# A change to a kernel

A Trainium2 kernel in Tile for eight cores. Each change is traced through the code before it is run; then its result is given, and at the end why.

## The inputs

From the reference program:

~~~python
D_MODEL = 1024
BATCH = 1
SEQ = 256
DEPTH = 2
PLE_DIM = 256
D_FF = 2752
M_HEADS = 4
M_HEAD_DIM = 256
M_WIDTH = M_HEADS * M_HEAD_DIM
M_CHUNK = 64
CONV_K = 4
A_Q_HEADS = 16
A_KV_HEADS = 4
A_HEAD_DIM = 64
A_GROUP = A_Q_HEADS // A_KV_HEADS
A_WIDTH = A_Q_HEADS * A_HEAD_DIM
A_KV_WIDTH = A_KV_HEADS * A_HEAD_DIM
WINDOW = 128
A_BLOCK = 128
EPS = 1e-6
N_IN = 4 * M_WIDTH + 2 * M_HEADS + A_WIDTH + 2 * A_KV_WIDTH + 2 * D_MODEL
kernel_name = "hybrid_mlstm_swa_macaron_ple"
_drawn_inputs = setup_float32
def setup_float32(seed: int = 0) -> dict:
    key = jax.random.key(0)
    ks = jax.random.split(key, 32)
    def w(k, fan_in, fan_out, scale=1.0):
        return jax.random.normal(k, (DEPTH, fan_in, fan_out), jnp.float32) * (scale * fan_in ** -0.5)
    def gain(k, n):
        return 1.0 + 0.05 * jax.random.normal(k, (DEPTH, n), jnp.float32)
    f_bias = jnp.linspace(3.0, 6.0, M_HEADS, dtype=jnp.float32)[None, :] + 0.1 * jax.random.normal(ks[10], (DEPTH, M_HEADS), jnp.float32)
    return {
        "x": jax.random.normal(ks[0], (BATCH, SEQ, D_MODEL), jnp.float32),
        "p": jax.random.normal(ks[1], (DEPTH, BATCH, SEQ, PLE_DIM), jnp.float32),
        "ffn1_norm": gain(ks[2], D_MODEL),
        "ffn1_w_gate": w(ks[3], D_MODEL, D_FF),
        "ffn1_w_up": w(ks[4], D_MODEL, D_FF),
        "ffn1_w_down": w(ks[5], D_FF, D_MODEL, 0.5),
        "mix_norm": gain(ks[6], D_MODEL),
        "w_in": w(ks[7], D_MODEL, N_IN),
        "m_conv_w": jax.random.normal(ks[8], (DEPTH, CONV_K, 2 * M_WIDTH), jnp.float32) * (CONV_K ** -0.5),
        "m_conv_b": 0.02 * jax.random.normal(ks[9], (DEPTH, 2 * M_WIDTH), jnp.float32),
        "m_igate_b": 0.1 * jax.random.normal(ks[11], (DEPTH, M_HEADS), jnp.float32),
        "m_fgate_b": f_bias,
        "m_out_norm": gain(ks[12], M_WIDTH),
        "a_q_norm": gain(ks[13], A_HEAD_DIM),
        "a_k_norm": gain(ks[14], A_HEAD_DIM),
        "a_sinks": 0.5 * jax.random.normal(ks[15], (DEPTH, A_Q_HEADS), jnp.float32),
        "w_branch_m": w(ks[16], M_WIDTH, D_MODEL),
        "w_branch_a": w(ks[17], A_WIDTH, D_MODEL),
        "w_out": w(ks[18], D_MODEL, D_MODEL, 0.5),
        "ffn2_norm": gain(ks[19], D_MODEL),
        "ffn2_w_gate": w(ks[20], D_MODEL, D_FF),
        "ffn2_w_up": w(ks[21], D_MODEL, D_FF),
        "ffn2_w_down": w(ks[22], D_FF, D_MODEL, 0.5),
        "ple_norm": gain(ks[23], D_MODEL),
        "ple_gate_w": w(ks[24], D_MODEL, D_MODEL),
        "ple_proj_w": w(ks[25], PLE_DIM, D_MODEL, 0.5),
    }
def setup_float32(seed=0):
    import zlib
    import numpy as np
    out = dict(_drawn_inputs(seed))
    spreads = {}
    factors = {'ffn1_norm': 3.786,
     'mix_norm': 3.174,
     'm_conv_b': 46.192,
     'm_igate_b': 200.0,
     'm_out_norm': 5.676,
     'a_q_norm': 8.0,
     'a_k_norm': 8.0,
     'a_sinks': 56.852,
     'ffn2_norm': 4.157,
     'ple_norm': 37.663}
    for name, (base, spread) in spreads.items():
        noise = np.random.default_rng([zlib.crc32(name.encode()), seed]).standard_normal(out[name].shape)
        drawn = base * np.exp(spread * noise) if base else spread * noise
        out[name] = __import__('jax').numpy.asarray(drawn.astype(out[name].dtype))
    for name, factor in factors.items():
        out[name] = (out[name] * factor).astype(out[name].dtype)
    return out
def setup_inputs():
    return {k: jnp.asarray(v).astype(jnp.bfloat16) for k, v in setup_float32(0).items()}
~~~

## The kernel

This version passes the check below. Parts that the changes do not touch are left out, as marked.

~~~python
import math
import concourse.bass as bass
from concourse import mybir
BF = mybir.dt.bfloat16
HF = mybir.dt.float16
F32 = mybir.dt.float32
AF = mybir.ActivationFunctionType
ALU = mybir.AluOpType
AX = mybir.AxisListType
GROUP = [list(range(8))]
ALL = ("core_a", "core_b", "hbm")
PAIR = ("core_a", "core_b")
P = 128
T = 256
KC = 8
EPS = 1e-6
HALF = (slice(0, 128), slice(128, 256))
def input_shard_spec():
    return {
        "ffn1_w_gate": (None, None, ALL),
        "ffn1_w_up": (None, None, ALL),
        "ffn1_w_down": (None, ALL, None),
# ... lines 23 to 37 left out
    }
def kernel(tc, ins, outs):
    nc = tc.nc
    pid = nc.sync.partition_id()
    head = nc.sync.snap(pid // 2)
# ... lines 43 to 50 left out
class Kernel:
    def __init__(self, tc, nc, ins, outs, pid, head, cp, wp, xp, kp, pp):
        self.tc, self.nc, self.ins, self.outs = tc, nc, ins, outs
        self.pid, self.head = pid, head
        self.cp, self.wp, self.xp, self.kp, self.pp = cp, wp, xp, kp, pp
    def const(self, name, shape, dt):
        return self.cp.tile(shape, dt, name=name, tag=name)
    def work(self, name, shape, dt, bufs=2):
        if name in ("it", "ft", "ab", "lf", "nm"):
            return self.kp.tile(shape, dt, name=name, tag="rowf", bufs=3)
        if name in ("am", "d2", "hm", "ma", "mm", "tp", "pls", "t1", "gz"):
            return self.kp.tile(shape, dt, name=name, tag="f32", bufs=4)
        if name in ("hb", "ho"):
            return self.kp.tile(shape, dt, name=name, tag={"hb": "hg", "ho": "sq"}[name], bufs=2)
        if name in ("aqk", "ar", "tg", "asq", "qn", "act", "hmb", "ha", "mg", "e2"):
            bufs = 1
        return self.kp.tile(shape, dt, name=name, tag=name, bufs=bufs)
    def psA(self, name, dt=F32, shape=None):
        return self.pp.tile(shape or [P, 512], dt, name=name, tag="A", bufs=4)
    def psB(self, name, dt=F32, shape=None):
        return self.pp.tile(shape or [P, 512], dt, name=name, tag="B", bufs=3)
    def psS(self, name, dt=F32, shape=None):
        return self.pp.tile(shape or [P, 512], dt, name=name, tag="S", bufs=1)
    def run(self):
        nc, tc = self.nc, self.tc
        self.h = self.const("hres", [P, T], F32)
        self.last = None
        self.load_x()
        self.plan()
        self.need("f1", 0)
        self.need("mixif", 0)
        self.need("mixaqk", 0)
        self.small_params()
        self.consts()
        self.pend = []
        self.sem_i = self.hi = self.ai = 0
        self.shared = {}
        with tc.collective(replica_groups=GROUP, shared_outs=self.exchange_tiles(), sems=54) as cc:
            self.cc = cc
            eng = mybir.EngineType
            guard = tc.manual_schedule(engines={eng.PE, eng.Activation, eng.DVE, eng.Pool})
# ... lines 92 to 99 left out
            guard.__exit__(None, None, None)
    def table(self, name):
        self.nc.scalar.preload_act_table_set({"silu": "silu_and_others", "ln": "natural_log_exp_and_others"}[name])
    def mm(self, *a, **k):
        self.last = self.nc.tensor.matmul(*a, **k)
        return self.last
    def warm(self, n):
        if n <= 0:
            return
        pw = self.psS("wm")
        for _ in range(n):
            self.nc.tensor.matmul(pw[:], self.wz[:, 0:P], self.wz[:], start=True, stop=True)
    def emit(self, gate):
        key, cost, fn = self.queue.pop(0)
        d = fn()
        if gate is not None:
            self.tc.add_manual_dep(d.ins, gate.ins.name, mybir.DependencyInfo(mybir.DependencyClass.Sync, mybir.DependencyReason.DATA), reason="weight load pacing")
        return cost
    def pump(self, us):
        self.credit = min(self.credit + us, 2.0)
        while self.queue and self.credit > 0.5 * self.queue[0][1]:
            self.credit -= self.emit(self.last)
    def need(self, nm, L):
        while any(q[0] == (nm, L) for q in self.queue):
            self.emit(self.last)
        return self.W[{"mix": "mix", "pps": "ple"}.get(nm[:3], nm), L]
    def plan(self):
        nc, ins = self.nc, self.ins
        pid, head = self.pid, self.head
        self.W, self.queue, self.credit = {}, [], 0.0
        W = self.W
        def lazy(key, name, shape, bufs=2):
            def get():
                d = W.setdefault(key, {})
                if name not in d:
                    d[name] = self.wtile(name, shape, bufs)
                return d[name]
            return get
        def add(key, cost, out, src):
            self.queue.append((key, cost, lambda: nc.sync.dma_start(out=out(), in_=src())))
        def ffn(L, nm, key):
            key = (key, L)
            wg, wu, wd = lazy(key, "wg", [P, KC, 344]), lazy(key, "wu", [P, KC, 344]), lazy(key, "wd", [P, 3, 1024])
# ... lines 143 to 149 left out
        def mix(L):
            key = ("mix", L)
            win = ins["w_in"]
            def sub(n):
                return ("mix" + n, L)
            def sl(s, t, c0, off, n, cost, ks=(0, 8)):
                add(sub(s), cost, lambda: t()[:, ks[0] : ks[1], c0 : c0 + n], lambda: win[L, :, bass.ds(off, n)].rearrange("(k p) f -> p k f", p=P)[:, ks[0] : ks[1], :])
            t = lazy(key, "wifr", [P, KC, 8])
            add(sub("if"), 0.45, lambda: t()[:], lambda: win[L, :, 4096:4104].rearrange("(k p) f -> p k f", p=P))
            aqk = lazy(key, "waqk", [P, KC, 256])
            sl("aqk", aqk, 0, pid * P + 4104, P, 1.4)
            sl("aqk", aqk, 128, head * 64 + 5128, 64, 0.8)
            v = lazy(key, "wv", [P, KC, 320])
            sl("v", v, 0, pid * P + 2048, P, 1.4)
            sl("v", v, 128, head * 512 + 2176 - pid * P, P, 1.4)
            sl("v", v, 256, head * 64 + 5384, 64, 0.8)
            qk = lazy(key, "wqk", [P, KC, 512])
            for o in range(2):
                for k in (0, 4):
                    sl("qk", qk, o * 256, head * 256 + o * 1024, 256, 0.73, (k, k + 4))
            g = lazy(key, "wgt", [P, KC, 384])
            sl("g", g, 0, pid * P + 3072, P, 1.4)
            b = lazy(key, "wb", [P, 3, KC, P])
            sl("g", g, 256, pid * P + 6664, P, 1.4)
            add(sub("b"), 1.4, lambda: b()[:, 1], lambda: ins["w_branch_a"][L].rearrange("(k p) f -> p k f", p=P))
            sl("g", g, 128, pid * P + 5640, P, 1.4)
            add(sub("b"), 1.4, lambda: b()[:, 0], lambda: ins["w_branch_m"][L].rearrange("(k p) f -> p k f", p=P))
            add(sub("b"), 1.4, lambda: b()[:, 2], lambda: ins["w_out"][L].rearrange("(k p) f -> p k f", p=P))
        def ple(L):
            key = ("ple", L)
            wg, wp, pn = lazy(key, "wpg", [P, KC, P]), lazy(key, "wpp", [P, 2, P]), lazy(key, "pn", [P, 2, T])
            kp = ("pps", L)
            add(kp, 0.4, lambda: pn()[:], lambda: ins["p"][L, 0].rearrange("(a p) f -> p a f", p=P))
            add(kp, 0.4, lambda: wp()[:], lambda: ins["ple_proj_w"][L].rearrange("(k p) f -> p k f", p=P))
            return lambda: add(key, 1.4, lambda: wg()[:], lambda: ins["ple_gate_w"][L].rearrange("(k p) f -> p k f", p=P))
        for L in range(2):
# ... lines 186 to 189 left out
            rest()
    def share(self, L, name, shape, dt, init=None, bufs=1):
        key = (L, name)
        if key not in self.shared:
            t = self.work(name, shape, dt, bufs=bufs)
            if init is not None:
                init(t)
            self.shared[key] = t
        return self.shared[key]
    def consts(self):
        nc = self.nc
        self.identf = self.const("identf", [P, P], F32)
# ... lines 202 to 211 left out
        self.inv_d = self.const("inv_d", [8, 1], BF)
# ... lines 213 to 217 left out
        self.nhalf = self.const("nhalf", [P, 2], F32)
        nc.vector.memset(self.nhalf[:], -0.5)
        self.epsc = self.const("epsc", [P, 1], F32)
        nc.vector.memset(self.epsc[:], EPS)
        self.inv8 = self.const("inv8", [8, P], BF)
# ... lines 223 to 229 left out
        self.onerow = self.const("onerow", [1, T], F32)
# ... lines 231 to 244 left out
    def exchange_tiles(self):
        xp = self.xp
        n = 3
        self.hT = [xp.tile([P, KC, T], HF, name=f"hT{i}", tag=f"hT{i}") for i in range(n)]
        self.st = [xp.tile([8, T], BF, name=f"st{i}", tag=f"st{i}") for i in range(n)]
        self.a2a = [xp.tile([P, KC, T], HF, name=f"a2a{i}", tag=f"a2a{i}") for i in range(2)]
        self.hmG = xp.tile([P, KC, T], HF, name="hmG", tag="hmG")
        self.haG = xp.tile([P, KC, T], HF, name="haG", tag="haG")
        self.mgG = xp.tile([P, KC, T], HF, name="mgG", tag="mgG")
        self.outG = xp.tile([P, 2, KC, P], BF, name="outG", tag="outG")
        return [t[:] for t in [*self.hT, *self.st, *self.a2a, self.hmG, self.haG, self.mgG, self.outG]]
    def sem(self):
        s = self.cc.sems[self.sem_i]
        self.sem_i += 1
        return s
    def gather(self, dst, src, pat="R p f -> S p R f", **kw):
        s = self.sem()
        kw = kw or {"repeat": pat}
        inc = self.cc.remote_dma_broadcast_einops(dst, src, remote_sem=s, **kw)
        self.cc.wait_inc(s, inc, acquire=[dst])
    def load_x(self):
        nc = self.nc
        x = self.ins["x"]
        self.xa = self.kp.tile([P, 2, 1024], BF, name="xa", tag="dn", bufs=1)
        for a in range(2):
            nc.sync.dma_start(out=self.xa[:, a, :], in_=x[0, a * P : (a + 1) * P, :])
        self.xo = self.const("xo", [P, 2, P], BF)
        self.prow = self.const("prow", [10, P], BF)
        self.frow = self.const("frow", [8, P], BF)
        ins = self.ins
        nc.scalar.dma_start(out=self.frow[:], in_=ins["ffn1_norm"][0].rearrange("(k p) -> k p", p=P))
        self.crow = self.const("crow", [10, 512], BF)
    def small_params(self):
        nc, ins = self.nc, self.ins
        nc.sync.dma_start(out=self.prow[0:2, :], in_=ins["ffn1_norm"][:, bass.ds(self.pid * P, P)])
        nc.sync.dma_start(out=self.xo[:], in_=ins["x"][0, :, bass.ds(self.pid * P, P)].rearrange("(a p) f -> p a f", p=P))
        for o in range(2):
            nc.sync.dma_start(out=self.crow[0:8, o * 256 : (o + 1) * 256], in_=ins["m_conv_w"][:, :, bass.ds(self.head * 256 + o * 1024, 256)].rearrange("l j c -> (l j) c"))
            nc.sync.dma_start(out=self.crow[8:10, o * 256 : (o + 1) * 256], in_=ins["m_conv_b"][:, bass.ds(self.head * 256 + o * 1024, 256)])
    def first_input(self):
        nc = self.nc
        xT = self.xT = self.hT[2]
        self.warm(7)
        self.gf = self.const("gf", [P, 8], F32)
        pw = self.psS("pgf", BF, [P, 8])
        nc.tensor.transpose(pw[:], self.frow[:], self.ident[0:8, 0:8])
        nc.vector.tensor_copy(self.gf[:], pw[:])
        self.xms = self.const("xms", [P, 2], F32)
        self.table("silu")
        junk = self.kp.tile([P, 1024], BF, name="junk", tag="sc", bufs=2)
        for a in range(2):
            nc.scalar.activation(junk[:], self.xa[:, a, :], AF.Square, scale=1.0 / 32, accum_out=self.xms[:, a : a + 1])
        self.param_loads()
        for half in range(2):
            pt = self.psA("xtp", BF, [P, 4, T])
            for a in range(2):
                for k in range(4):
                    kk = half * 4 + k
                    nc.tensor.transpose(pt[:, k, a * P : (a + 1) * P], self.xa[:, a, kk * P : (kk + 1) * P], self.ident[:])
            for k in range(4):
                kk = half * 4 + k
                nc.vector.tensor_scalar(xT[:, kk, :], pt[:, k, :], self.gf[:, kk : kk + 1], None, ALU.mult)
    def param_loads(self):
        nc, ins = self.nc, self.ins
# ... lines 309 to 318 left out
    def param_transposes(self):
        nc = self.nc
        nc.scalar.activation(self.arow[:, 64:128], self.arow[:, 0:64], AF.Copy)
        pw = self.psB("pgp", BF, [P, 16])
        nc.tensor.transpose(pw[:, 0:10], self.prow[:], self.ident[0:10, 0:10])
        nc.tensor.transpose(pw[:, 10:14], self.arow[:], self.ident[0:4, 0:4])
        pc = self.psB("pcw", BF, [P, 4, 16])
        for i in range(4):
            nc.tensor.transpose(pc[:, i, 0:10], self.crow[:, i * P : (i + 1) * P], self.ident[0:10, 0:10])
        pt = self.psB("pt", BF, [P, T])
        for a in range(2):
            nc.tensor.transpose(pt[:, a * P : (a + 1) * P], self.xo[:, a, :], self.ident[:])
        return pw, pc, pt
    def conv_params(self, pw, pc, pt):
        nc = self.nc
        self.gp = self.const("gp", [P, 10], F32)
        nc.vector.tensor_copy(self.gp[:], pw[:, 0:10])
        nc.vector.tensor_copy(self.h[:], pt[:])
        self.ga = self.const("ga", [P, 4], F32)
        nc.vector.tensor_copy(self.ga[:], pw[:, 10:14])
        self.cwp = self.const("cwp", [P, 4, 10], F32)
        nc.vector.tensor_copy(self.cwp[:], pc[:, :, 0:10])
        self.gph = self.const("gph", [P, 8], F32)
        nc.vector.tensor_scalar(self.gph[:], self.gp[:, 0:8], 0.5, None, ALU.mult)
        self.g_mo = self.const("g_mo", [P, 2], F32)
        nc.vector.tensor_scalar(self.g_mo[:], self.gp[:, 8:10], 0.5, None, ALU.mult)
        self.g_aqm = self.const("g_aqm", [P, 2, 2], F32)
        nc.vector.memset(self.g_aqm[:], 0.0)
        for e in range(2):
            es = slice(e * 64, (e + 1) * 64)
            nc.vector.tensor_copy(self.g_aqm[es, :, e], self.ga[es, 0:2])
        self.g_ak = self.ga[:, 2:4]
        self.sink = self.const("sink", [P, 4], F32)
        nc.vector.tensor_copy(self.sink[:], self.sinkb[:])
        self.sink8 = self.const("sink8", [P, 4], F32)
        nc.vector.tensor_scalar(self.sink8[:], self.sink[:], 8.0, None, ALU.mult)
        self.gb = self.const("gb", [1, 4], F32)
        nc.vector.tensor_copy(self.gb[:], self.gbb[:])
    def conv_diag(self, L):
        nc = self.nc
        dg = self.wp.tile([P, 4, 4, P], BF, name="dg", tag="dg", bufs=1)
        for i in range(4):
            for j in range(4):
                nc.vector.tensor_scalar(dg[:, i, j, :], self.ident[:], self.cwp[:, i, 4 * L + j : 4 * L + j + 1], None, ALU.mult)
        return dg
    def wtile(self, name, shape, bufs):
        return self.wp.tile(shape, BF, name=name, tag=name, bufs=bufs)
    def pre_h(self, gi):
        if gi is None:
            return None
        hgp = self.work("hgp", [P, T], F32, bufs=1)
        self.nc.vector.tensor_scalar(hgp[:], self.h[:], self.gp[:, gi : gi + 1], None, ALU.mult)
        return hgp
# ... lines 372 to 387 left out
        ps = self.psS("pst", F32, [1, P])
# ... lines 389 to 392 left out
    def defer(self, x, sq):
        self.pend.append((x, sq))
    def flush(self):
        for x, sq in self.pend:
            self.send_st(x, sq)
        self.pend = []
    def recv(self):
        i = (self.hi - 1) % 3
        return self.hT[i], self.st[i]
    def rstd_col(self, x, st):
        nc = self.nc
        rcol = self.work("rcol", [P, 1], F32, bufs=4)
        vc = self.work("vc", [P, 1], F32)
# ... lines 406 to 412 left out
        return rcol
    def rstd_row(self, x, rcol, R):
        pr = self.psS("pr", F32, [P, P])
        self.mm(pr[:], rcol[:].to_broadcast([P, P]), self.identf[:], start=True, stop=True)
        self.nc.scalar.activation(R[:, HALF[x]], pr[:], AF.Copy)
    def ffn(self, L, nm, gnext):
# ... lines 419 to 425 left out
        a2a = self.a2a[self.ai % 2]
        self.ai += 1
        act = self.work("act", [P, 3, T], HF)
        R = self.work("R", [P, T], F32, 1)
        def pgu(x, m, pg, slot, u):
            mw = 128 if m < 2 else 88
            wt = (wg, wu)[u]
            for k in range(KC):
                self.mm(pg[0:mw, slot, u, :], wt[:, k, m * P : m * P + mw], hT[:, k, HALF[x]], start=(k == 0), stop=(k == 7))
                if k == 0 and u == 0 and (x == 0 or (nm, L) != ("f1", 0)):
                    self.pump(0.0 if x + m == 0 else 1.6)
        def evict(x, m0, n, mw, pg):
            ts = HALF[x]
            rb = R[0:mw, ts][:, None, :].to_broadcast([mw, n, P])
            t1 = self.work("t1", [P, 2, P], F32)
            nc.vector.tensor_tensor(t1[0:mw, 0:n, :], pg[0:mw, 0:n, 0, :], rb, ALU.mult)
            sg = self.work("sg", [P, 2, P], HF)
            nc.scalar.activation(sg[0:mw, 0:n, :], t1[0:mw, 0:n, :], AF.Silu)
            t2 = self.work("t2", [P, 2, P], HF)
            nc.vector.tensor_tensor(t2[0:mw, 0:n, :], pg[0:mw, 0:n, 1, :], rb, ALU.mult)
            nc.vector.tensor_tensor(act[0:mw, m0 : m0 + n, ts], sg[0:mw, 0:n, :], t2[0:mw, 0:n, :], ALU.mult)
        for x in range(2):
# ... lines 448 to 455 left out
            evict(x, 0, 2, P, pg)
            pg = self.psB("pgu", F32, [P, 2, 2, P])
            pgu(x, 2, pg, 0, 0)
            pgu(x, 2, pg, 0, 1)
            evict(x, 2, 1, 88, pg)
        dn = self.work("dn", [P, 2, KC, P], HF, 1)
        for x in range(2):
            ts = HALF[x]
            pd = [self.psA(f"pd{i}", F32, [P, 4, P]) for i in range(2)]
            for m in range(3):
                mw = 128 if m < 2 else 88
                for c in range(KC):
                    self.mm(pd[c // 4][:, c % 4, :], wd[0:mw, m, c * P : (c + 1) * P], act[0:mw, m, ts], start=(m == 0 and c % 4 == 0), stop=(m == 2), skip_group_check=True)
            nc.vector.tensor_copy(dn[:, x, 0:4, :], pd[0][:])
# ... lines 470 to 474 left out
                else:
                    self.conv_params(*tr)
        hgp = self.pre_h(gnext)
        if nm == "f1":
            self.table("ln")
            self.prep_mix(L)
        self.warm(2)
        self.hop("po", lambda x, k: (self.ident[:], a2a[:, k, HALF[x]]), hgp, gnext)
    def hop(self, name, operands, hgp, gnext):
        sq = None
        for x in range(2):
            po = self.psB(name, F32, [P, P])
            for k in range(KC):
                lhs, rhs = operands(x, k)
                self.mm(po[:], lhs, rhs, start=(k == 0), stop=(k == 7))
            sq = self.send_h(x, po[:], hgp, gnext)
            if x == 0:
                self.warm(3)
                self.send_st(0, sq)
        self.defer(1, sq)
    def prep_mix(self, L):
        nc = self.nc
        self.need("mixif", L)
        w = self.need("mixaqk", L)
        w["if"] = self.wtile("wif", [P, KC, 33], 2)
        head = nc.gpsimd.snap(nc.gpsimd.partition_id() // 2)
        nc.gpsimd.memset(w["if"][:], 0.0)
        for i in range(2):
            nc.gpsimd.tensor_copy(w["if"][:, :, 32 * i : 32 * i + 1], w["wifr"][:, :, bass.ds(head + 4 * i, 1)])
        nc.gpsimd.tensor_copy(w["waqk"][:, :, 192:256], w["waqk"][:, :, 128:192])
    def mix(self, L, gnext):
        nc = self.nc
        hT, st = self.recv()
        w = self.need("mixaqk", L)
        Ls = slice(L, L + 1)
        W = lambda n, s, d, b=2: self.work(n, s, d, bufs=b)
        z = W("z", [P, 4, T + 3], HF, 1)
        nc.vector.memset(z[:, :, 0:3], 0.0)
        qk = W("qkT", [P, 4, T], HF, 1)
        v = W("vv", [P, 2, 320], HF, 1)
        kn = W("kn", [P, T], HF, 1)
        rB = W("rB", [1, T], F32, 1)
        rC = W("rC", [1, T], F32, 1)
        rG = W("rG", [1, T], F32, 1)
        cc = W("ccol", [P, 2], F32, 1)
        dg = self.conv_diag(L)
        hgp = self.pre_h(gnext)
        paq = self.psB("paq", F32, [P, 2, T])
        for x in range(2):
            for i in range(2):
                for k in range(KC):
                    self.mm(paq[:, i, HALF[x]], w["waqk"][:, k, i * P : (i + 1) * P], hT[:, k, HALF[x]], start=(k == 0), stop=(k == 7))
                    if k == 0:
                        self.pump(0.8)
                self.flush()
        asq = W("asq", [P, 2, T], BF)
        nc.scalar.activation(asq[:], paq[:], AF.Square)
        pR = self.psS("pR", F32, [P, T])
        self.mm(pR[:], self.inv8[:], st[:], start=True, stop=True)
        R = W("R", [P, T], F32, 1)
        nc.scalar.activation(R[:], pR[:], AF.Ln, bias=self.epsc[:])
        nc.scalar.activation(R[:], R[:], AF.Exp, scale=-0.5)
        pif = self.psB("pif", F32, [33, T])
        for k in range(KC):
            self.mm(pif[:], w["if"][:, k, :], hT[:, k, :], start=(k == 0), stop=(k == 7))
            if k == 0:
                self.pump(1.0)
        ift = W("ift", [33, T], F32, 1)
        nc.vector.tensor_tensor(ift[:], pif[:], R[0:33], ALU.mult)
        ft = W("ft", [1, T], F32)
        nc.vector.tensor_scalar(ft[:], ift[32:33, :], self.gb[:, 2 + L : 3 + L], None, ALU.add)
        pss = self.psA("pss", F32, [P, 2, T])
        for i in range(2):
            self.mm(pss[:, i, :], self.eps8[:], st[:], start=(i == 0), stop=False, skip_group_check=True)
        for i in range(2):
            self.mm(pss[:, i, :], self.blk[:], asq[:, i, :], start=False, stop=True, skip_group_check=True)
        pcol = self.psS("pcol", F32, [P, 2])
        for a in range(2):
            self.mm(pcol[:, a : a + 1], st[:, HALF[a]], self.inv_d[:], start=True, stop=True)
        ar = W("ar", [P, 2, T], F32)
        nc.scalar.activation(ar[:], pss[:], AF.Ln, bias=self.eps2[:])
        nc.scalar.activation(ar[:], ar[:], AF.Exp, scale=-0.5)
        ab = W("ab", [1, T], F32)
        nc.vector.scalar_tensor_tensor(ab[:], ft[:], -1.0, ft[:], ALU.mult, ALU.max)
        nc.scalar.activation(ab[:], ab[:], AF.Exp, scale=-1.0)
        nc.scalar.activation(ab[:], ab[:], AF.Ln, bias=1.0)
        rcol = W("rcol2", [P, 2], F32)
        nc.scalar.activation(rcol[:], pcol[:], AF.Ln, bias=self.epsc[:])
        nc.scalar.activation(rcol[:], rcol[:], AF.Exp, scale=-0.5)
        qn = W("qn", [P, 2, T], HF)
        nc.vector.scalar_tensor_tensor(kn[:], paq[:, 1, :], self.g_ak[:, Ls], ar[:, 1, :], ALU.mult, ALU.mult)
        for e in range(2):
            nc.vector.scalar_tensor_tensor(qn[:, e, :], paq[:, 0, :], self.g_aqm[:, L, e : e + 1], ar[:, 0, :], ALU.mult, ALU.mult)
        lf = W("lf", [1, T], F32)
        nc.vector.scalar_tensor_tensor(lf[:], ft[:], 0.0, ab[:], ALU.min, ALU.subtract)
        nc.vector.tensor_tensor_scan(rB[:], self.onerow[:], lf[:], 0.0, ALU.mult, ALU.add)
        self.need("mixv", L)
        for a in range(2):
            pv = self.psB("pv", F32, [P, 320])
            for k in range(KC):
                self.mm(pv[:], hT[:, k, HALF[a]], w["wv"][:, k, :], start=(k == 0), stop=(k == 7))
                if k == 0:
                    self.pump(2.0)
# ... lines 578 to 589 left out
        def soft(a):
            nk = a + 1
            psc = pscs[a]
            mx = W("mx", [P, 2], F32)
            nc.vector.tensor_reduce(mx[:], psc[:], AX.X, ALU.max)
            cols = slice(2 * L, 2 * L + 2)
            nc.vector.tensor_tensor(mx[:], mx[:], self.sink8[:, cols], ALU.max)
            nmx = W("nmx", [P, 2], F32)
            nc.vector.tensor_scalar(nmx[:], mx[:], -0.125, None, ALU.mult)
            es_ = W("es_", [P, 2], F32)
            nc.vector.tensor_tensor(es_[:], self.sink[:, cols], nmx[:], ALU.add)
            pe = W("pe", [P, 2, nk * P], F32)
            rs = W("rs", [P, 2], F32)
            for e in range(2):
                nc.scalar.activation(pe[:, e, :], psc[:, e, :], AF.Exp, bias=nmx[:, e : e + 1], scale=0.125, accum_out=rs[:, e : e + 1])
            nc.scalar.activation(es_[:], es_[:], AF.Exp)
            scs[a] = (nk, pe, rs, es_)
        pTs = {}
        def probs(a):
            nk, pe, rs, es_ = scs[a]
            nc.vector.tensor_tensor(rs[:], rs[:], es_[:], ALU.add)
            nc.vector.reciprocal(rs[:], rs[:])
            pb = W("pb", [P, 2, nk * P], HF)
            for e in range(2):
                nc.vector.tensor_scalar(pb[:, e, :], pe[:, e, :], rs[:, e : e + 1], None, ALU.mult)
            ptp = self.psS("ptp", HF, [P, 2, 2, P])
            for e in range(2):
                for n in range(nk):
                    nc.tensor.transpose(ptp[:, e, n, :], pb[:, e, n * P : (n + 1) * P], self.identh[:])
            pT = W("pT", [P, 2, 2, P], HF)
            nc.vector.tensor_copy(pT[:, :, 0:nk, :], ptp[:, :, 0:nk, :])
            pTs[a] = (nk, pT)
        pzs = {}
        def qmm(i):
            pz = pzs[i] = self.psB("pz", F32, [P, T])
            for k in range(KC):
                self.mm(pz[:], w["wqk"][:, k, i * P : (i + 1) * P], hT[:, k, :], start=(k == 0), stop=(k == 7))
                if k == 0:
                    self.pump(1.5)
        def zev(i):
            nc.vector.tensor_tensor(z[:, i, 3 : 3 + T], pzs[i][:], R[:], ALU.mult)
        gz = W("gz3", [P, 3, T], HF, 1)
        tg = W("tg", [P, 3, T], HF)
        def gmm(i):
            pg = self.psB("pg3", F32, [P, T])
            for k in range(KC):
                self.mm(pg[:], w["wgt"][:, k, i * P : (i + 1) * P], hT[:, k, :], start=(k == 0), stop=(k == 7))
                if k == 0 and i == 0:
                    self.pump(1.0)
            nc.vector.tensor_tensor(gz[:, i, :], pg[:], R[:], ALU.mult)
        self.need("mixqk", L)
        qmm(0)
        nc.vector.scalar_tensor_tensor(rC[:], ift[0:1, :], self.gb[:, Ls], rB[:], ALU.add, ALU.subtract)
        nc.vector.tensor_tensor_scan(rG[:], self.onerow[:], rC[:], 0.0, ALU.mult, ALU.max)
        soft(0)
        zev(0)
        soft(1)
        qmm(1)
        pG = self.psA("pG", F32, [P, 3, P])
        for i, a in enumerate((0, 1, 1)):
            self.mm(pG[:, i, :], self.mone[:], rG[:, HALF[a]], start=(i == 0), stop=(i == 1), skip_group_check=True)
        for i in (0, 2):
            self.mm(pG[:, i, :], self.ident[:], self.maskT[:], start=False, stop=True, skip_group_check=True)
        pc = self.psS("pc", F32, [P, 2])
        for a in range(2):
            self.mm(pc[:, a : a + 1], rC[:, HALF[a]], self.onerow[:, 0:1], start=True, stop=True)
        nc.vector.tensor_copy(cc[:], pc[:])
        am = W("am3", [P, 3, P], F32, 1)
        zev(1)
        nm = W("nm", [1, T], F32)
        nc.gpsimd.tensor_tensor(nm[:], rB[:], rG[:], ALU.add)
        nc.vector.tensor_scalar(nm[:], nm[:], -28.0, None, ALU.max)
        for i, a in enumerate((0, 0, 1)):
            nc.scalar.activation(am[:, i, :], pG[:, i, :], AF.Exp, bias=cc[:, a : a + 1])
        e2 = W("e2", [1, T], BF)
        nc.scalar.activation(e2[:], nm[:], AF.Exp, scale=-2.0, bias=self.lneps[:])
        self.table("silu")
        qmm(2)
        self.need("mixg", L)
        gmm(0)
        qmm(3)
        probs(0)
        zev(2)
        zev(3)
        for i in range(4):
            pcv = self.psB("pcv", F32, [P, T])
            for j in range(4):
                self.mm(pcv[:], dg[:, i, j, :], z[:, i, j : j + T], start=(j == 0), stop=(j == 3))
            self.pump(1.0)
            nc.scalar.activation(qk[:, i, :], pcv[:], AF.Silu, bias=self.cb(L, i))
        probs(1)
        Pms, hms, sqns, d2s = [], [], [], []
        for x in range(2):
            pS = self.psB("pS", F32, [P, 2, P])
            for j in range(x + 1):
                for d in range(2):
                    self.mm(pS[:, j, :], qk[:, 2 + d, HALF[j]], qk[:, d, HALF[x]], start=(d == 0), stop=(d == 1))
            Pm = W("Pm", [P, 2, P], HF)
            nc.vector.scalar_tensor_tensor(Pm[:, 0 : x + 1, :], pS[:, 0 : x + 1, :], 0.0625, am[:, x : 2 * x + 1, :], ALU.mult, ALU.mult)
            Pms.append(Pm)
        pha = self.psS("pha", F32, [P, T])
        for a in range(2):
            nk, pT = pTs[a]
            for e in range(2):
                for n in range(nk):
                    self.mm(pha[e * 64 : (e + 1) * 64, HALF[a]], v[:, n, 256:320], pT[:, e, n, :], start=(n == 0), stop=(n == nk - 1))
        ha = W("ha", [P, T], HF)
        nc.vector.tensor_copy(ha[:], pha[:])
        self.gather(self.haG[:], ha[:])
        nc.scalar.activation(tg[:, 0, :], gz[:, 0, :], AF.Tanh, scale=0.5)
        self.table("ln")
        nc.vector.tensor_scalar(tg[:, 0, :], tg[:, 0, :], 1.0, None, ALU.add)
        for x in range(2):
            Pm = Pms[x]
            pn = self.psA("pn", F32, [P, 3, P])
            for i in range(3):
                for j in range(x + 1):
# ... lines 707 to 718 left out
        for x in range(2):
# ... lines 720 to 726 left out
            nc.scalar.activation(d2[:], d2[:], AF.Ln)
            nc.scalar.activation(d2[:], d2[:], AF.Exp, scale=-0.5)
        for x in range(2):
            self.hm_out(x, hmb, hms[x], d2s[x])
        self.table("silu")
        gmm(2)
        gmm(1)
        nc.scalar.activation(tg[:, 1:3, :], gz[:, 1:3, :], AF.Tanh, scale=0.5)
        self.need("mixb", L)
        pa = self.psB("pa", F32, [P, T])
        for k in range(KC):
            self.mm(pa[:], w["wb"][:, 1, k, :], self.haG[:, k, :], start=(k == 0), stop=(k == 7))
# ... lines 739 to 753 left out
    def hm_out(self, x, hmb, hm1, d2):
        self.nc.vector.tensor_tensor(hmb[:, x, :], hm1[:], d2[:], ALU.mult)
        self.gather(self.hmG[:, :, HALF[x]], hmb[:, x, :])
    def cb(self, L, i):
        return self.cwp[:, i, 8 + L : 9 + L]
    def ple_proj(self, L):
        nc = self.nc
        w = self.need("pps", L)
        wp, pn = w["wpp"], w["pn"]
        pT = self.kp.tile([P, 2, T], BF, name="plT", tag="asq", bufs=1)
# ... lines 764 to 771 left out
        pls = self.pls = self.kp.tile([P, T], HF, name="plsb", tag="plsb", bufs=1)
        nc.vector.tensor_copy(pls[:], pl[:])
    def ple(self, L, gnext):
# ... lines 775 to 777 left out
        hT, st = self.recv()
        R = self.work("R", [P, T], F32, 1)
# ... lines 780 to 815 left out
~~~

## The check

Each version is built for the chip and then run in the instruction-level simulator with its race detector on. The run must end, and the outputs must be finite and agree with the reference within bounds. A version can fail by a data race, a semaphore race, a deadlock, NaN or inf, wrong values, a read of memory that it has not written, or a refusal by the build. The simulator fills memory that was never written with NaN and refuses most reads of bytes that still belong to an earlier tile. Tile gives a tile its slot at its first write; tiles of one tag take their slots in the order in which the code first writes them, while other ready work may be reordered; a deadlock over slots is found when the kernel is built.

## Change 1, to the kernel above

~~~diff
--- before.py
+++ after.py
@@ -75,6 +75,7 @@
         nc, tc = self.nc, self.tc
         self.h = self.const("hres", [P, T], F32)
         self.last = None
+        self.base = nc.tensor.snap(nc.tensor.partition_id() // 2 * 2)
         self.load_x()
         self.plan()
         self.need("f1", 0)
@@ -85,7 +86,7 @@
         self.pend = []
         self.sem_i = self.hi = self.ai = 0
         self.shared = {}
-        with tc.collective(replica_groups=GROUP, shared_outs=self.exchange_tiles(), sems=54) as cc:
+        with tc.collective(replica_groups=GROUP, shared_outs=self.exchange_tiles(), sems=56) as cc:
             self.cc = cc
             eng = mybir.EngineType
             guard = tc.manual_schedule(engines={eng.PE, eng.Activation, eng.DVE, eng.Pool})
@@ -159,16 +160,15 @@
             aqk = lazy(key, "waqk", [P, KC, 256])
             sl("aqk", aqk, 0, pid * P + 4104, P, 1.4)
             sl("aqk", aqk, 128, head * 64 + 5128, 64, 0.8)
+            qk = lazy(key, "wqk", [P, KC, 256])
+            for o in range(2):
+                sl("qk", qk, o * P, pid * P + o * 1024, P, 1.4)
+            g = lazy(key, "wgt", [P, KC, 384])
+            sl("o", g, 0, pid * P + 3072, P, 1.4)
             v = lazy(key, "wv", [P, KC, 320])
             sl("v", v, 0, pid * P + 2048, P, 1.4)
             sl("v", v, 128, head * 512 + 2176 - pid * P, P, 1.4)
             sl("v", v, 256, head * 64 + 5384, 64, 0.8)
-            qk = lazy(key, "wqk", [P, KC, 512])
-            for o in range(2):
-                for k in (0, 4):
-                    sl("qk", qk, o * 256, head * 256 + o * 1024, 256, 0.73, (k, k + 4))
-            g = lazy(key, "wgt", [P, KC, 384])
-            sl("g", g, 0, pid * P + 3072, P, 1.4)
             b = lazy(key, "wb", [P, 3, KC, P])
             sl("g", g, 256, pid * P + 6664, P, 1.4)
             add(sub("b"), 1.4, lambda: b()[:, 1], lambda: ins["w_branch_a"][L].rearrange("(k p) f -> p k f", p=P))
@@ -251,8 +251,9 @@
         self.hmG = xp.tile([P, KC, T], HF, name="hmG", tag="hmG")
         self.haG = xp.tile([P, KC, T], HF, name="haG", tag="haG")
         self.mgG = xp.tile([P, KC, T], HF, name="mgG", tag="mgG")
+        self.qkG = xp.tile([P, 8, 2, T], HF, name="qkG", tag="qkG")
         self.outG = xp.tile([P, 2, KC, P], BF, name="outG", tag="outG")
-        return [t[:] for t in [*self.hT, *self.st, *self.a2a, self.hmG, self.haG, self.mgG, self.outG]]
+        return [t[:] for t in [*self.hT, *self.st, *self.a2a, self.hmG, self.haG, self.mgG, self.qkG, self.outG]]
     def sem(self):
         s = self.cc.sems[self.sem_i]
         self.sem_i += 1
@@ -273,14 +274,14 @@
         self.frow = self.const("frow", [8, P], BF)
         ins = self.ins
         nc.scalar.dma_start(out=self.frow[:], in_=ins["ffn1_norm"][0].rearrange("(k p) -> k p", p=P))
-        self.crow = self.const("crow", [10, 512], BF)
+        self.crow = self.const("crow", [10, 2 * P], BF)
     def small_params(self):
         nc, ins = self.nc, self.ins
         nc.sync.dma_start(out=self.prow[0:2, :], in_=ins["ffn1_norm"][:, bass.ds(self.pid * P, P)])
         nc.sync.dma_start(out=self.xo[:], in_=ins["x"][0, :, bass.ds(self.pid * P, P)].rearrange("(a p) f -> p a f", p=P))
         for o in range(2):
-            nc.sync.dma_start(out=self.crow[0:8, o * 256 : (o + 1) * 256], in_=ins["m_conv_w"][:, :, bass.ds(self.head * 256 + o * 1024, 256)].rearrange("l j c -> (l j) c"))
-            nc.sync.dma_start(out=self.crow[8:10, o * 256 : (o + 1) * 256], in_=ins["m_conv_b"][:, bass.ds(self.head * 256 + o * 1024, 256)])
+            nc.sync.dma_start(out=self.crow[0:8, o * P : (o + 1) * P], in_=ins["m_conv_w"][:, :, bass.ds(self.pid * P + o * 1024, P)].rearrange("l j c -> (l j) c"))
+            nc.sync.dma_start(out=self.crow[8:10, o * P : (o + 1) * P], in_=ins["m_conv_b"][:, bass.ds(self.pid * P + o * 1024, P)])
     def first_input(self):
         nc = self.nc
         xT = self.xT = self.hT[2]
@@ -322,8 +323,8 @@
         pw = self.psB("pgp", BF, [P, 16])
         nc.tensor.transpose(pw[:, 0:10], self.prow[:], self.ident[0:10, 0:10])
         nc.tensor.transpose(pw[:, 10:14], self.arow[:], self.ident[0:4, 0:4])
-        pc = self.psB("pcw", BF, [P, 4, 16])
-        for i in range(4):
+        pc = self.psB("pcw", BF, [P, 2, 16])
+        for i in range(2):
             nc.tensor.transpose(pc[:, i, 0:10], self.crow[:, i * P : (i + 1) * P], self.ident[0:10, 0:10])
         pt = self.psB("pt", BF, [P, T])
         for a in range(2):
@@ -336,17 +337,12 @@
         nc.vector.tensor_copy(self.h[:], pt[:])
         self.ga = self.const("ga", [P, 4], F32)
         nc.vector.tensor_copy(self.ga[:], pw[:, 10:14])
-        self.cwp = self.const("cwp", [P, 4, 10], F32)
+        self.cwp = self.const("cwp", [P, 2, 10], F32)
         nc.vector.tensor_copy(self.cwp[:], pc[:, :, 0:10])
         self.gph = self.const("gph", [P, 8], F32)
         nc.vector.tensor_scalar(self.gph[:], self.gp[:, 0:8], 0.5, None, ALU.mult)
         self.g_mo = self.const("g_mo", [P, 2], F32)
         nc.vector.tensor_scalar(self.g_mo[:], self.gp[:, 8:10], 0.5, None, ALU.mult)
-        self.g_aqm = self.const("g_aqm", [P, 2, 2], F32)
-        nc.vector.memset(self.g_aqm[:], 0.0)
-        for e in range(2):
-            es = slice(e * 64, (e + 1) * 64)
-            nc.vector.tensor_copy(self.g_aqm[es, :, e], self.ga[es, 0:2])
         self.g_ak = self.ga[:, 2:4]
         self.sink = self.const("sink", [P, 4], F32)
         nc.vector.tensor_copy(self.sink[:], self.sinkb[:])
@@ -356,8 +352,8 @@
         nc.vector.tensor_copy(self.gb[:], self.gbb[:])
     def conv_diag(self, L):
         nc = self.nc
-        dg = self.wp.tile([P, 4, 4, P], BF, name="dg", tag="dg", bufs=1)
-        for i in range(4):
+        dg = self.wp.tile([P, 2, 4, P], BF, name="dg", tag="dg", bufs=1)
+        for i in range(2):
             for j in range(4):
                 nc.vector.tensor_scalar(dg[:, i, j, :], self.ident[:], self.cwp[:, i, 4 * L + j : 4 * L + j + 1], None, ALU.mult)
         return dg
@@ -459,6 +455,8 @@
             pgu(x, 2, pg, 0, 1)
             evict(x, 2, 1, 88, pg)
         dn = self.work("dn", [P, 2, KC, P], HF, 1)
+        if nm == "f1":
+            self.prep_mix(L)
         for x in range(2):
             ts = HALF[x]
             pd = [self.psA(f"pd{i}", F32, [P, 4, P]) for i in range(2)]
@@ -475,9 +473,6 @@
                 else:
                     self.conv_params(*tr)
         hgp = self.pre_h(gnext)
-        if nm == "f1":
-            self.table("ln")
-            self.prep_mix(L)
         self.warm(2)
         self.hop("po", lambda x, k: (self.ident[:], a2a[:, k, HALF[x]]), hgp, gnext)
     def hop(self, name, operands, hgp, gnext):
@@ -496,78 +491,103 @@
         nc = self.nc
         self.need("mixif", L)
         w = self.need("mixaqk", L)
-        w["if"] = self.wtile("wif", [P, KC, 33], 2)
         head = nc.gpsimd.snap(nc.gpsimd.partition_id() // 2)
-        nc.gpsimd.memset(w["if"][:], 0.0)
+        nc.gpsimd.memset(w["waqk"][:, :, 192:256], 0.0)
         for i in range(2):
-            nc.gpsimd.tensor_copy(w["if"][:, :, 32 * i : 32 * i + 1], w["wifr"][:, :, bass.ds(head + 4 * i, 1)])
-        nc.gpsimd.tensor_copy(w["waqk"][:, :, 192:256], w["waqk"][:, :, 128:192])
+            nc.gpsimd.tensor_copy(w["waqk"][:, :, 192 + 32 * i : 193 + 32 * i], w["wifr"][:, :, bass.ds(head + 4 * i, 1)])
     def mix(self, L, gnext):
         nc = self.nc
         hT, st = self.recv()
         w = self.need("mixaqk", L)
         Ls = slice(L, L + 1)
         W = lambda n, s, d, b=2: self.work(n, s, d, bufs=b)
-        z = W("z", [P, 4, T + 3], HF, 1)
+        z = W("z", [P, 2, T + 3], HF, 1)
         nc.vector.memset(z[:, :, 0:3], 0.0)
-        qk = W("qkT", [P, 4, T], HF, 1)
+        qk = W("qkT", [P, 2, T], HF, 1)
         v = W("vv", [P, 2, 320], HF, 1)
-        kn = W("kn", [P, T], HF, 1)
+        kn = W("kn", [64, T], HF, 1)
         rB = W("rB", [1, T], F32, 1)
         rC = W("rC", [1, T], F32, 1)
         rG = W("rG", [1, T], F32, 1)
         cc = W("ccol", [P, 2], F32, 1)
         dg = self.conv_diag(L)
         hgp = self.pre_h(gnext)
-        paq = self.psB("paq", F32, [P, 2, T])
+        gz = W("gz3", [P, 3, T], HF, 1)
+        tg = W("tg", [P, 3, T], HF)
+        def proj(ps, wt, c0):
+            for k in range(KC):
+                self.mm(ps, wt[:, k, c0 : c0 + P], hT[:, k, :], start=(k == 0), stop=(k == 7))
+        def gmm(i):
+            pg = self.psB("pg3", F32, [P, T])
+            proj(pg[:], w["wgt"], i * P)
+            nc.vector.tensor_tensor(gz[:, i, :], pg[:], R[:], ALU.mult)
+        self.need("mixqk", L)
+        pzs = [self.psB("pz", F32, [P, T]) for i in range(2)]
         for x in range(2):
             for i in range(2):
                 for k in range(KC):
-                    self.mm(paq[:, i, HALF[x]], w["waqk"][:, k, i * P : (i + 1) * P], hT[:, k, HALF[x]], start=(k == 0), stop=(k == 7))
-                    if k == 0:
-                        self.pump(0.8)
+                    self.mm(pzs[i][:, HALF[x]], w["wqk"][:, k, i * P : (i + 1) * P], hT[:, k, HALF[x]], start=(k == 0), stop=(k == 7))
                 self.flush()
-        asq = W("asq", [P, 2, T], BF)
-        nc.scalar.activation(asq[:], paq[:], AF.Square)
-        pR = self.psS("pR", F32, [P, T])
-        self.mm(pR[:], self.inv8[:], st[:], start=True, stop=True)
+        self.need("mixo", L)
+        pcol = self.psS("pcol", F32, [P, 2])
+        for a in range(2):
+            self.mm(pcol[:, a : a + 1], st[:, HALF[a]], self.inv_d[:], start=True, stop=True)
+        vc = W("vc2", [P, 2], F32)
+        nc.vector.tensor_scalar(vc[:], pcol[:], EPS, None, ALU.add)
+        rcol = W("rcol2", [P, 2], F32)
+        nc.gpsimd.tensor_tensor(rcol[:], vc[:], self.nhalf[:], ALU.pow)
         R = W("R", [P, T], F32, 1)
-        nc.scalar.activation(R[:], pR[:], AF.Ln, bias=self.epsc[:])
-        nc.scalar.activation(R[:], R[:], AF.Exp, scale=-0.5)
-        pif = self.psB("pif", F32, [33, T])
-        for k in range(KC):
-            self.mm(pif[:], w["if"][:, k, :], hT[:, k, :], start=(k == 0), stop=(k == 7))
-            if k == 0:
-                self.pump(1.0)
+        pg0 = self.psB("pg3", F32, [P, T])
+        proj(pg0[:], w["wgt"], 0)
+        pr = self.psS("pr", F32, [P, T])
+        for a in range(2):
+            self.mm(pr[:, HALF[a]], rcol[:, a : a + 1].to_broadcast([P, P]), self.identf[:], start=True, stop=True)
+        nc.scalar.activation(R[:], pr[:], AF.Copy)
+        for i in range(2):
+            nc.vector.tensor_tensor(z[:, i, 3 : 3 + T], pzs[i][:], R[:], ALU.mult)
+        nc.vector.tensor_tensor(gz[:, 0, :], pg0[:], R[:], ALU.mult)
+        paq = [self.psA("paq", F32, [P, T]) for i in range(2)]
+        proj(paq[1][:], w["waqk"], P)
+        self.pump(1.0)
         ift = W("ift", [33, T], F32, 1)
-        nc.vector.tensor_tensor(ift[:], pif[:], R[0:33], ALU.mult)
+        nc.vector.tensor_tensor(ift[:], paq[1][64:97, :], R[64:97], ALU.mult)
         ft = W("ft", [1, T], F32)
         nc.vector.tensor_scalar(ft[:], ift[32:33, :], self.gb[:, 2 + L : 3 + L], None, ALU.add)
+        ab = W("ab", [1, T], F32)
+        nc.vector.scalar_tensor_tensor(ab[:], ft[:], -1.0, ft[:], ALU.mult, ALU.max)
+        for i in range(2):
+            pcv = self.psB("pcv", F32, [P, T])
+            for j in range(4):
+                self.mm(pcv[:], dg[:, i, j, :], z[:, i, j : j + T], start=(j == 0), stop=(j == 3))
+            nc.scalar.activation(qk[:, i, :], pcv[:], AF.Silu, bias=self.cb(L, i))
+        nc.scalar.activation(tg[:, 0, :], gz[:, 0, :], AF.Tanh, scale=0.5)
+        self.table("ln")
+        self.gather(self.qkG[:].rearrange("p r i t -> p r (i t)"), qk[:].rearrange("p i t -> p (i t)"))
+        nc.scalar.activation(ab[:], ab[:], AF.Exp, scale=-1.0)
+        nc.scalar.activation(ab[:], ab[:], AF.Ln, bias=1.0)
+        proj(paq[0][:], w["waqk"], 0)
+        asq = W("asq", [P, 2, T], BF)
+        for i in range(2):
+            nc.scalar.activation(asq[:, i, :], paq[i][:], AF.Square)
         pss = self.psA("pss", F32, [P, 2, T])
         for i in range(2):
             self.mm(pss[:, i, :], self.eps8[:], st[:], start=(i == 0), stop=False, skip_group_check=True)
         for i in range(2):
             self.mm(pss[:, i, :], self.blk[:], asq[:, i, :], start=False, stop=True, skip_group_check=True)
-        pcol = self.psS("pcol", F32, [P, 2])
-        for a in range(2):
-            self.mm(pcol[:, a : a + 1], st[:, HALF[a]], self.inv_d[:], start=True, stop=True)
         ar = W("ar", [P, 2, T], F32)
         nc.scalar.activation(ar[:], pss[:], AF.Ln, bias=self.eps2[:])
         nc.scalar.activation(ar[:], ar[:], AF.Exp, scale=-0.5)
-        ab = W("ab", [1, T], F32)
-        nc.vector.scalar_tensor_tensor(ab[:], ft[:], -1.0, ft[:], ALU.mult, ALU.max)
-        nc.scalar.activation(ab[:], ab[:], AF.Exp, scale=-1.0)
-        nc.scalar.activation(ab[:], ab[:], AF.Ln, bias=1.0)
-        rcol = W("rcol2", [P, 2], F32)
-        nc.scalar.activation(rcol[:], pcol[:], AF.Ln, bias=self.epsc[:])
-        nc.scalar.activation(rcol[:], rcol[:], AF.Exp, scale=-0.5)
-        qn = W("qn", [P, 2, T], HF)
-        nc.vector.scalar_tensor_tensor(kn[:], paq[:, 1, :], self.g_ak[:, Ls], ar[:, 1, :], ALU.mult, ALU.mult)
-        for e in range(2):
-            nc.vector.scalar_tensor_tensor(qn[:, e, :], paq[:, 0, :], self.g_aqm[:, L, e : e + 1], ar[:, 0, :], ALU.mult, ALU.mult)
+        nc.vector.tensor_scalar(tg[:, 0, :], tg[:, 0, :], 1.0, None, ALU.add)
         lf = W("lf", [1, T], F32)
         nc.vector.scalar_tensor_tensor(lf[:], ft[:], 0.0, ab[:], ALU.min, ALU.subtract)
         nc.vector.tensor_tensor_scan(rB[:], self.onerow[:], lf[:], 0.0, ALU.mult, ALU.add)
+        nc.vector.scalar_tensor_tensor(rC[:], ift[0:1, :], self.gb[:, Ls], rB[:], ALU.add, ALU.subtract)
+        nc.vector.tensor_tensor_scan(rG[:], self.onerow[:], rC[:], 0.0, ALU.mult, ALU.max)
+        qn = W("qn", [64, 2, T], HF)
+        nc.vector.scalar_tensor_tensor(kn[:], paq[1][0:64, :], self.ga[0:64, 2 + L : 3 + L], ar[0:64, 1, :], ALU.mult, ALU.mult)
+        for e in range(2):
+            es = slice(e * 64, (e + 1) * 64)
+            nc.vector.scalar_tensor_tensor(qn[:, e, :], paq[0][es, :], self.ga[es, L : L + 1], ar[es, 0, :], ALU.mult, ALU.mult)
         self.need("mixv", L)
         for a in range(2):
             pv = self.psB("pv", F32, [P, 320])
@@ -619,32 +639,9 @@
             pT = W("pT", [P, 2, 2, P], HF)
             nc.vector.tensor_copy(pT[:, :, 0:nk, :], ptp[:, :, 0:nk, :])
             pTs[a] = (nk, pT)
-        pzs = {}
-        def qmm(i):
-            pz = pzs[i] = self.psB("pz", F32, [P, T])
-            for k in range(KC):
-                self.mm(pz[:], w["wqk"][:, k, i * P : (i + 1) * P], hT[:, k, :], start=(k == 0), stop=(k == 7))
-                if k == 0:
-                    self.pump(1.5)
-        def zev(i):
-            nc.vector.tensor_tensor(z[:, i, 3 : 3 + T], pzs[i][:], R[:], ALU.mult)
-        gz = W("gz3", [P, 3, T], HF, 1)
-        tg = W("tg", [P, 3, T], HF)
-        def gmm(i):
-            pg = self.psB("pg3", F32, [P, T])
-            for k in range(KC):
-                self.mm(pg[:], w["wgt"][:, k, i * P : (i + 1) * P], hT[:, k, :], start=(k == 0), stop=(k == 7))
-                if k == 0 and i == 0:
-                    self.pump(1.0)
-            nc.vector.tensor_tensor(gz[:, i, :], pg[:], R[:], ALU.mult)
-        self.need("mixqk", L)
-        qmm(0)
-        nc.vector.scalar_tensor_tensor(rC[:], ift[0:1, :], self.gb[:, Ls], rB[:], ALU.add, ALU.subtract)
-        nc.vector.tensor_tensor_scan(rG[:], self.onerow[:], rC[:], 0.0, ALU.mult, ALU.max)
         soft(0)
-        zev(0)
+        self.pump(1.5)
         soft(1)
-        qmm(1)
         pG = self.psA("pG", F32, [P, 3, P])
         for i, a in enumerate((0, 1, 1)):
             self.mm(pG[:, i, :], self.mone[:], rG[:, HALF[a]], start=(i == 0), stop=(i == 1), skip_group_check=True)
@@ -655,7 +652,6 @@
             self.mm(pc[:, a : a + 1], rC[:, HALF[a]], self.onerow[:, 0:1], start=True, stop=True)
         nc.vector.tensor_copy(cc[:], pc[:])
         am = W("am3", [P, 3, P], F32, 1)
-        zev(1)
         nm = W("nm", [1, T], F32)
         nc.gpsimd.tensor_tensor(nm[:], rB[:], rG[:], ALU.add)
         nc.vector.tensor_scalar(nm[:], nm[:], -28.0, None, ALU.max)
@@ -663,27 +659,16 @@
             nc.scalar.activation(am[:, i, :], pG[:, i, :], AF.Exp, bias=cc[:, a : a + 1])
         e2 = W("e2", [1, T], BF)
         nc.scalar.activation(e2[:], nm[:], AF.Exp, scale=-2.0, bias=self.lneps[:])
-        self.table("silu")
-        qmm(2)
-        self.need("mixg", L)
-        gmm(0)
-        qmm(3)
         probs(0)
-        zev(2)
-        zev(3)
-        for i in range(4):
-            pcv = self.psB("pcv", F32, [P, T])
-            for j in range(4):
-                self.mm(pcv[:], dg[:, i, j, :], z[:, i, j : j + T], start=(j == 0), stop=(j == 3))
-            self.pump(1.0)
-            nc.scalar.activation(qk[:, i, :], pcv[:], AF.Silu, bias=self.cb(L, i))
+        self.pump(1.5)
         probs(1)
         Pms, hms, sqns, d2s = [], [], [], []
         for x in range(2):
             pS = self.psB("pS", F32, [P, 2, P])
             for j in range(x + 1):
                 for d in range(2):
-                    self.mm(pS[:, j, :], qk[:, 2 + d, HALF[j]], qk[:, d, HALF[x]], start=(d == 0), stop=(d == 1))
+                    s = bass.ds(self.base + d, 1)
+                    self.mm(pS[:, j, :], self.qkG[:, s, 1, HALF[j]].squeeze(1), self.qkG[:, s, 0, HALF[x]].squeeze(1), start=(d == 0), stop=(d == 1))
             Pm = W("Pm", [P, 2, P], HF)
             nc.vector.scalar_tensor_tensor(Pm[:, 0 : x + 1, :], pS[:, 0 : x + 1, :], 0.0625, am[:, x : 2 * x + 1, :], ALU.mult, ALU.mult)
             Pms.append(Pm)
@@ -693,12 +678,10 @@
             for e in range(2):
                 for n in range(nk):
                     self.mm(pha[e * 64 : (e + 1) * 64, HALF[a]], v[:, n, 256:320], pT[:, e, n, :], start=(n == 0), stop=(n == nk - 1))
+        self.pump(1.0)
         ha = W("ha", [P, T], HF)
         nc.vector.tensor_copy(ha[:], pha[:])
         self.gather(self.haG[:], ha[:])
-        nc.scalar.activation(tg[:, 0, :], gz[:, 0, :], AF.Tanh, scale=0.5)
-        self.table("ln")
-        nc.vector.tensor_scalar(tg[:, 0, :], tg[:, 0, :], 1.0, None, ALU.add)
         for x in range(2):
             Pm = Pms[x]
             pn = self.psA("pn", F32, [P, 3, P])
@@ -729,6 +712,7 @@
         for x in range(2):
             self.hm_out(x, hmb, hms[x], d2s[x])
         self.table("silu")
+        self.need("mixg", L)
         gmm(2)
         gmm(1)
         nc.scalar.activation(tg[:, 1:3, :], gz[:, 1:3, :], AF.Tanh, scale=0.5)
~~~

### Trace

1. The diff, in order.
- `run`: adds `self.base` on the tensor queue; `sems` goes from 54 to 56.
- `plan`: `wqk` shrinks to [P, 8, 256]; `wgt` columns 0:128 load under `mixo`, ahead of `wv`.
- `exchange_tiles`: new shared `qkG` [P, 8, 2, T].
- `crow`, `pcw`, `cwp`, `dg`: four blocks become two; `g_aqm` is dropped.
- `ffn`: `prep_mix` moves ahead of the down projection; the "ln" preload is removed.
- `prep_mix`: gate columns go into `waqk` 192:256; `wif` goes.
- `mix`: q/k projection and conv move first, one gather per layer is added, `R` comes through `pow` and a matmul, and `paq` moves to tag A.
- `pS` reads `qkG` at a register offset; tables and `need("mixg")` move.

2. `self.base`: does the pair index pick the right blocks? For pid 5, `5 // 2 * 2` = 4, so `bass.ds(self.base + d, 1)` gives 4 and 5. For pid 0 it gives 0 and 1, and for pid 7 it gives 6 and 7, inside the axis of 8. Core r loads q from `pid * P` and k from `pid * P + 1024`. Head h previously used `head * 256`, which is 2h·128, so slots 2h and 2h+1 hold its two halves. The index `i` is 0 for q and 1 for k, and `pS` takes 1 as stationary and 0 as moving, like the old `2 + d` and `d`. The offset is in the free dimension; dim 0 stays the partitions, as the Trainium skill's SBUF page requires of an operand.

3. Conv parameters: `crow` columns `o * P` hold the same channels as `wqk` columns `o * P`. Transposes run for i = 0, 1 into `pc` [P, 2, 16]; `cwp` is [P, 2, 10], and `cb` reads column 8+L. `conv_diag` reads 4L+j, at most 7. The shapes agree.

4. Weight loads: `need("mixo", L)` maps to the dictionary `("mix", L)` and empties the queue through the `o` entry, so `wgt` columns 0:128 are issued before `proj(pg0[:], w["wgt"], 0)`. Columns 128:384 arrive through `need("mixg", L)`, now directly ahead of `gmm(2)`. `need("mixqk", L)` precedes the `pz` loop, and `need("mixv", L)` stays before `pv`. With the removed `pump` calls, loads become later, but each reader still has its `need`. No weight is read unloaded.

5. Gate columns: DMAs fill `waqk` 0:128 and 128:192, and the Pool memset fills 192:256. The copies then set 192 (i=0) and 224 (i=1). `proj(paq[1][:], w["waqk"], P)` takes 128:256, so k is on partitions 0:64, the input gate on 64, the forget gate on 96, and the rest are zero. `paq[1][64:97, :]` and `R[64:97]` both start at 64; one is PSUM and one SBUF, so there is one PSUM tensor input and one SBUF input. `ift[0:1]` and `ift[32:33]` are the two gates. Memset and copy are both Pool work on the same partitions, and Tile tracks the overlap.

6. Earlier `prep_mix`: can Pool block on a load that needs Pool later? `need` emits whatever is left of `mixif` and `mixaqk`, gated on `self.last`, a matmul already issued in the gate/up phase. The queue entries ahead of these include that layer's f1 loads, whose gate and up weights those matmuls already required. No cycle appears in the printed lines. The a2a send in the down-projection loop is left out; it would only start later.

7. `R`: `pcol` gives the mean square per token column, `vc` adds EPS, and Pool raises [P, 2] to `nhalf` [P, 2], both SBUF operands. Then `rcol[:, a : a + 1].to_broadcast([P, P])` times `identf` yields rcol[n] in every row, the form of `rstd_row`. Two `start=True` groups share a bank, but the first is complete when the second clears bits, so its data stay. `rcol2` remains [P, 2] for the omitted `pv` eviction.

8. PSUM tags. B has three slots: `pz0`, `pz1`, `pg0`. `pcv0` needs `pz0` back, freed by the DVE write of `z[:, 0]`; that needs `R`, from `pr`, which precedes `pcv0` on TensorE. `pcv1` takes `pz1`. S has one slot: `pst` in `flush`, `pcol`, `pr`; `pr` waits for `vc`, which waits for nothing later. A has four: `paq[1]`, `paq[0]`, `pss`, then scores (partly left out). A second score tile would need one of these slots back; `pss` is freed by the ACT Ln into `ar`, which itself precedes the scores in data. So no slot cycle is visible.

9. Does `pzs` lose partial sums? The order is pz0 half 0, pz1 half 0, pz0 half 1, pz1 half 1. Each eight-step chain closes before the next `start=True` in its bank. Nothing is lost.

10. Row tag `rowf`, three slots: `ft`, `ab`, `lf`, `nm`. `nm` takes `ft`'s slot after `lf` is computed from it. This closes.

11. ACT against DVE: ACT runs the `R` copy, Silu 0 and 1, Tanh, the ln table, Exp and Ln on `ab`, then Square, Ln, Exp. DVE runs z0, z1, gz0, `ift`, `ft`, `ab`, then the `tg` add (after Tanh), `lf` (after Ln), and `kn` (after `ar`). Every cross wait points backward. Silu and Tanh precede the ln preload; Exp and Ln follow it until the silu preload before the last Tanh.

12. Attention: `qn` [64, 2, T] takes `paq[0][es]`, `ar[es, 0]` and `ga[es]`, all starting at 64 for e=1, with output at 0. `kn` is [64, T]. A 64-row contraction equals the old 128-row one with masked halves. `asq[:, 1]` now also squares the gates on partitions 64:128; `blk` is left out, and equivalence needs its two blocks of 64 to stay separate, as the old two-head use of `paq[:, 0]` implies. The score lines are partly left out.

13. Gather: the source `p (i t)` is [P, 512], the destination `p r (i t)` is [P, 8, 512], and the default pattern fits with f=512. One new semaphore per layer makes 54+2 = 56.

14. Reuse of `qkG` in layer 1: could core r overwrite it while core s still reads layer 0? The `pS` matmuls on s feed `Pm`, `pn`, `hmb` and then the `hmG` gathers for both halves; r waits for those before its branch projection, and so before layer 1. That chain orders the write. The source `qk` is also safe: s rewrites it only after data from all cores, each past its own `qkG` wait.

15. Space: `qkG` adds 8·2·256·2 = 8192 B per partition. `wqk` returns 2·4096 B, and `dg` another 2048, besides `z`, `qkT` and `wif`. The total falls.

16. Nothing found fails. The riskiest access is the cross-core `qkG` read and its reuse; `self.cc.wait_inc(s, inc, acquire=[dst])` closes the read, and the later `hmG` gathers close the reuse. Remaining doubt lies in register-offset matmul operands with `.squeeze(1)` and in the omitted score lines. The forecast is a pass.

Verdict before the run: it passes the check (chance of passing: 77 in 100).

### Result

The version passed the check.

## Why change 1 passed

A near version read memory that it had not written, or went out of bounds:

~~~text
concourse.bass_interp.WorkerFailure: Worker process crashed during simulation: 1 (exit code 1), 4 (exit code 1), 5 (exit code 1), 6 (exit code 1), 8 (exit code 1)
Worker 1 raised RuntimeError: Attempt to read data for sbuf tensor wgt_613 (id: 101) accessed memory that's uninitialized
(The other workers' errors are in this exception's `raised`, and on stderr.)
~~~

From that version to this one:

~~~diff
--- before.py
+++ after.py
@@ -641,4 +641,5 @@
             pTs[a] = (nk, pT)
         soft(0)
+        self.pump(1.5)
         soft(1)
         pG = self.psA("pG", F32, [P, 3, P])
@@ -660,4 +661,5 @@
         nc.scalar.activation(e2[:], nm[:], AF.Exp, scale=-2.0, bias=self.lneps[:])
         probs(0)
+        self.pump(1.5)
         probs(1)
         Pms, hms, sqns, d2s = [], [], [], []
@@ -677,4 +679,5 @@
                 for n in range(nk):
                     self.mm(pha[e * 64 : (e + 1) * 64, HALF[a]], v[:, n, 256:320], pT[:, e, n, :], start=(n == 0), stop=(n == nk - 1))
+        self.pump(1.0)
         ha = W("ha", [P, T], HF)
         nc.vector.tensor_copy(ha[:], pha[:])
@@ -710,4 +713,5 @@
             self.hm_out(x, hmb, hms[x], d2s[x])
         self.table("silu")
+        self.need("mixg", L)
         gmm(2)
         gmm(1)
~~~

The place most exposed is the split `wgt` load. Columns 0:128 are now queued under "mixo", while 256:384 and then 128:256 stay under "mixg", behind `wv`, and both `gmm` calls read them late. `self.need("mixg", L)` ahead of `gmm(2)` issues every remaining "mixg" entry before either read, so Tile sees the writes first.

The near version lacks that line and three pumps. Its message names `wgt_613` as uninitialized; it does not name the reading instruction. By the printed pump costs, the two `self.pump(2.0)` calls at `pv` issue columns 256:384 and then `w_branch_a`, leaving credit of at most 0.6. The load of 128:256 stays queued, so the likely reader is `gmm(1)`; pumps in left-out lines could alter this. `self.need("mixb", L)` would issue that load only after the read.

Here `self.pump(1.5)` after `soft(0)` likely issues it already. The `need` guarantees it whatever the credit. Before change 1, `self.need("mixg", L)` stood before `gmm(0)`.

The deciding rule, a load must be issued before the code that reads it, comes from the queue code and the message.

The trace in hindsight. Step 4 decided it: it pairs the reads of `wgt`, `wqk` and `wv` with their `need`, including "now directly ahead of `gmm(2)`". Its words "Columns 128:384 arrive through `need("mixg", L)`" overstate: by the printed credits, 256:384 likely goes out at a `pv` pump and 128:256 at the pump after `soft(0)`, the `need` being the guarantee. Step 6's `need` calls emit nothing: in layer 0 `run` issues "mixif" and "mixaqk" before any matmul, while `self.last` is still None, and in layer 1, by the printed costs, the pumps issue both before `prep_mix`. The 8192 B, the sum 54+2 = 56 for `sems` and the slot counts recount correctly.

Steps 6, 8, 12 and 14 lean on left-out lines: the a2a send, the scores, `blk`, and the branch projection that reads `hmG`. The pass settles in the simulator the register-offset operands with `.squeeze(1)` and the score lines that step 16 left in doubt; it settles nothing about the chip.

To carry over. When a change splits a lazily queued weight load into several keys, check that each column range is covered by a `need` before its first read; pumps issue loads by credit, and do not guarantee them.
